# A change to a kernel

A Trainium2 kernel in Tile. Each change is traced through the code before it is run; then its result is given, and at the end why.

## The inputs

From the reference program:

~~~python
D_MODEL = 1024
BATCH = 1
SEQ = 512
DEPTH = 2
DEC_BATCH = 8
DEC_SEQ = 16
PAST_LEN = 512
CHUNK = 64
HEAD_DIM = 64
EPS = 1e-6
A_HEADS = 8
A_WIDTH = A_HEADS * HEAD_DIM
SB_BLOCK = 128
B_HEADS = 4
B_DK = 64
B_DV = 128
B_KW = B_HEADS * B_DK
B_VW = B_HEADS * B_DV
B_GATE_RANK = 16
B_GATE_TEMP = 16.0
GLA_CHUNK = 64
C_HEADS = 16
C_WIDTH = C_HEADS * HEAD_DIM
C_LEFT_CHUNKS = 8
C_WINDOW = C_LEFT_CHUNKS * CHUNK
REL_MIN = -(CHUNK - 1)
REL_MAX = 128
N_REL = REL_MAX - REL_MIN + 1
D_FF = -(-8 * D_MODEL // (3 * 256)) * 256
N_AB = (DEPTH + 1) // 2
N_C = DEPTH // 2
AB_IN = 3 * A_WIDTH + 2 * B_KW + B_VW + B_GATE_RANK + B_VW
AB_OUT = A_WIDTH + B_VW
kernel_name = "hybrid_stickbreak_gla_chunkband_stream_step"
_first_inputs = setup_inputs
_narrow_inputs = setup_inputs
~~~

The reference program's inputs, by name, type and shape:

~~~text
x_prompt: float32 [1, 512, 1024]
x_sample: float32 [8, 16, 1024]
cache_a_k: float32 [1, 8, 512, 8, 64]
cache_a_v: float32 [1, 8, 512, 8, 64]
state_b: float32 [1, 8, 4, 64, 128]
cache_c_k: float32 [1, 8, 512, 16, 64]
cache_c_v: float32 [1, 8, 512, 16, 64]
norm_mix_g: float32 [2, 1024]
norm_ffn_g: float32 [2, 1024]
w_in_ab: float32 [1, 1024, 3088]
w_gate_b: float32 [1, 16, 256]
b_gate_b: float32 [1, 256]
norm_gla_g: float32 [1, 512]
w_out_ab: float32 [1, 1024, 1024]
w_qkv_c: float32 [1, 1024, 3072]
rel_bias_c: float32 [1, 16, 192]
w_out_c: float32 [1, 1024, 1024]
w_ffn_gate: float32 [2, 1024, 2816]
w_ffn_up: float32 [2, 1024, 2816]
w_ffn_down: float32 [2, 2816, 1024]
norm_final_g: float32 [1024]
~~~

## The kernel

This version passes the check below. Parts that the changes do not touch are left out, as marked.

~~~python
from contextlib import ExitStack, contextmanager, nullcontext
import concourse.bass as bass
import concourse.tile as tile
from concourse import mybir
from concourse.masks import make_identity
from concourse._compat import with_exitstack
F32 = mybir.dt.float32
F32R = mybir.dt.float32r
BF16 = mybir.dt.bfloat16
I32 = mybir.dt.int32
AF = mybir.ActivationFunctionType
ALU = mybir.AluOpType
PSUM = bass.MemoryType.PSUM
P = 128
D = 1024
NB = 5
NT = NB * P
SEQ = 512
DB = 8
DS = 16
# ... lines 21 to 29 left out
N5 = 18
NKR = 4
NKT = 2
NVR = 5
NWS = 6
# ... lines 35 to 47 stand in the diff
@with_exitstack
def kernel_body(
    ctx: ExitStack,
    tc: tile.TileContext,
    x_prompt, x_sample, cache_a_k, cache_a_v, state_b, cache_c_k, cache_c_v,
    norm_mix_g, norm_ffn_g, w_in_ab, w_gate_b, b_gate_b, norm_gla_g, w_out_ab,
    w_qkv_c, rel_ext, w_out_c, w_ffn_gate, w_ffn_up, w_ffn_down, norm_final_g,
    y_prompt, y_sample, a_k_prompt, a_v_prompt, a_k_sample, a_v_sample,
    b_state_prompt, b_state_sample, c_k_prompt, c_v_prompt, c_k_sample, c_v_sample,
):
    nc = tc.nc
    const = ctx.enter_context(tc.tile_pool(name="const", bufs=1))
    pool = ctx.enter_context(tc.tile_pool(name="pool", bufs=1))
    small = ctx.enter_context(tc.tile_pool(name="small", bufs=4))
    pps = ctx.enter_context(tc.tile_pool(name="pps", bufs=3, space=PSUM))
# ... lines 63 to 81 stand in the diff
            return pools[where].tile(shape, dt, tag=tag, bufs=bufs, name=name)
        return f
    t5 = tagged("t5", N5)
    kr_ = tagged("kr", NKR, "stage")
    kt_ = tagged("kt", NKT, "stage")
# ... lines 87 to 93 stand in the diff
    znew_ = tagged("znew", 2, "stage")
    kf_ = tagged("kf", 2, "stage")
    gt_ = tagged("gt", NGT, "stage")
    u2_ = tagged("u2", 5, "stage")
# ... lines 98 to 105 stand in the diff
    base = [0]
    @contextmanager
    def priority(p):
        old = tc.cur_priority
        if old >= 0:
            base[0] = old
        tc.cur_priority = p
        yield
        tc.cur_priority = old
    @contextmanager
    def plain():
        old = tc.cur_priority
        tc.cur_priority = base[0]
        yield
        tc.cur_priority = old
# ... lines 121 to 135 left out
    def load_g(i):
        src = (norm_mix_g, norm_ffn_g)[i % 2][i // 2]
# ... lines 138 to 170 left out
    nc.gpsimd.affine_select(
        out=rowm, in_=rowm, pattern=[[DS, DB]], compare_op=ALU.is_ge,
        fill=0.0, base=DS - 1, channel_multiplier=-1,
    )
    xs_flat = x_sample.rearrange("b t d -> (b t) d")
    def x_rows(src_p, src_s, b):
        return src_p[0, b * P:(b + 1) * P, :] if b < 4 else src_s
    last_exp = []
    def rstd_of(xt, sb=None):
        ss = small.tile([P, 2], F32, tag="ss", name="ss")
        for i in range(2):
            j = (sb or ws)([P, 512], "sqj")
            nc.scalar.activation(j, xt[i], AF.Square, scale=1.0 / 32.0, accum_out=ss[:, i:i + 1])
        v = small.tile([P, 1], F32, tag="rv", name="rv")
        r = small.tile([P, 1], F32, tag="rr", name="rr")
        a = small.tile([P, 1], F32, tag="ra", name="ra")
        V = nc.vector
        V.tensor_scalar(v, ss[:, 0:1], ss[:, 1:2], EPS, op0=ALU.add, op1=ALU.add)
        nc.scalar.activation(r, v, AF.Ln)
        last_exp[:] = [nc.scalar.activation(r, r, AF.Exp, scale=-0.5)]
# ... lines 191 to 200 stand in the diff
                nc.tensor.transpose(tp[:, j, :], h[:, j * P:(j + 1) * P], ident)
            for j in range(4):
                c = 4 * i + j
                if len(hT) == 4:
                    d = hT[c // 2][:, c % 2, b * P:(b + 1) * P]
                    if j % 2:
                        nc.vector.tensor_scalar(d, tp[:, j, :], gm[:, gi, c:c + 1], None, op0=ALU.mult)
                    else:
                        nc.scalar.activation(d, tp[:, j, :], AF.Copy, scale=gm[:, gi, c:c + 1])
                    continue
                H = hT[c][:, 0, b * P:(b + 1) * P]
                L = hT[c][:, 1, b * P:(b + 1) * P]
                g = gm[:, gi, c:c + 1]
                nc.scalar.activation(H, tp[:, j, :], AF.Copy, scale=g)
                nc.vector.scalar_tensor_tensor(
                    L, tp[:, j, :], g, H.bitcast(F32), op0=ALU.mult, op1=ALU.subtract)
    def new_hT(nm):
        return [t5([P, 2, NT], f"{nm}{c}", F32R) for c in range(8)]
    def new_fT(nm):
        return [t5([P, 2, NT], f"{nm}{c}") for c in range(4)]
    def load_raw(src, kc, n, name="raw"):
        raw = pool.tile([P, kc, n], F32, tag="raw", bufs=NRAW, name=name)
        nc.sync.dma_start(raw, src.rearrange("(k p) n -> p k n", p=P))
        return raw
    def split(rawv, kc, n):
        H = pool.tile([P, kc, n], F32R, tag="wh", bufs=NHL, name="wh")
        L = pool.tile([P, kc, n], F32R, tag="wl", bufs=NHL, name="wl")
        nc.scalar.copy(H, rawv)
        nc.vector.tensor_sub(L, rawv, H.bitcast(F32))
        return H, L
    def proj_ws(W, c0, hT, evac, n=P):
        raw = load_raw(W[:, c0:c0 + n], 8, n)
        ps = []
        HL = [split(raw[:, 4 * q:4 * q + 4, :], 4, n) for q in range(2)]
        def half(i):
            s = slice(320 * i, 320 * i + 320)
            ps.append(pp([n, 320], f"pw{i}"))
            for k in range(8):
                H, L = HL[k // 4]
                MM(ps[i], lhsT=H[:, k % 4, :], rhs=hT[k][:, 0, s], start=(k == 0), stop=False)
                MM(ps[i], lhsT=H[:, k % 4, :], rhs=hT[k][:, 1, s], start=False, stop=False)
                MM(ps[i], lhsT=L[:, k % 4, :], rhs=hT[k][:, 0, s], start=False, stop=(k == 7))
        half(0)
        half(1)
# ... lines 245 to 251 stand in the diff
            bs = slice(b * P, (b + 1) * P)
            H, L = HL[k]
            MM(ps[b], lhsT=lhs[k][:, 0, bs], rhs=H, start=(k == 0), stop=False)
            MM(ps[b], lhsT=lhs[k][:, 0, bs], rhs=L, start=False, stop=False)
            MM(ps[b], lhsT=lhs[k][:, 1, bs], rhs=H, start=False, stop=(k == K - 1))
        for k0 in range(0, K, kr):
            m = min(kr, K - k0)
            raw = load_raw(W[k0 * P:(k0 + m) * P, c0:c0 + n], m, n)
            for k in range(k0, k0 + m):
                H, L = split(raw[:, k - k0:k - k0 + 1, :], 1, n)
                HL.append((H[:, 0, :], L[:, 0, :]))
                if k < K - tail:
                    for b in range(NB):
                        mms(b, k)
        for b in range(NB):
            for k in range(K - tail, K):
                mms(b, k)
            evac(b, ps[b])
    def proj_as2(W, c0, n, hT, evac, by_block=False, early=False):
        ps = [pp([P, 2, 256], "pm") for _ in range(3)]
        HL = []
        def mms(b, q):
            bs = slice(b * P, (b + 1) * P)
            d = ps[b // 2][:, b % 2, :n]
            H, L = HL[q]
# ... lines 277 to 283 left out
        for k0 in (0, 4):
            with priority(2 * FIRST + 1000) if early else nullcontext():
                raw = load_raw(W[k0 * P:(k0 + 4) * P, c0:c0 + n], 4, n)
# ... lines 287 to 296 left out
    def evac_q(dst, bd):
        def f(ps):
            n1 = SEQ - 320
            for s, src in ((slice(0, 320), ps[0]), (slice(320, SEQ), ps[1][:, :n1])):
                H = dst[:, 0, s]
                nc.scalar.activation(H, src, AF.Copy, scale=0.125)
                nc.vector.scalar_tensor_tensor(
                    dst[:, 1, s], src, 0.125, H.bitcast(F32), op0=ALU.mult, op1=ALU.subtract)
            sv = ps[1][:, n1:].rearrange("p (b t) -> p b t", t=DS)
            for h in range(2):
                r = slice(64 * h, 64 * h + 64)
                nc.scalar.activation(bd[r, :, h, :], sv[r], AF.Copy, scale=0.125)
        return f
    def evac_k(dst, kfd, kout_p, kout_s, hp):
        def f(ps):
            n1 = SEQ - 320
            kf = kf_([P, SEQ], "kf")
            for s, src in ((slice(0, 320), ps[0]), (slice(320, SEQ), ps[1][:, :n1])):
                nc.scalar.copy(kf[:, s], src)
            nc.scalar.copy(kfd, ps[1][:, n1:])
            nc.scalar.copy(dst[:, 0, :], kf)
# ... lines 318 to 328 stand in the diff
            nc.gpsimd.dma_start(
                kout_p.rearrange("(b p) h d -> p b (h d)", p=P)[:, :, cs], kn[:, :4, :])
            nc.gpsimd.dma_start(
                kout_s.rearrange("b t h d -> (b t) (h d)")[:, cs], kn[:, 4, :])
        return f
    def stick_break(n, z, out):
        l = ws([P, n], "l")
        nc.scalar.activation(l, z, AF.Abs)
        nc.scalar.activation(l, l, AF.Exp, scale=-1.0)
        nc.scalar.activation(l, l, AF.Ln, bias=1.0)
        nc.vector.scalar_tensor_tensor(l, z, 0.0, l, op0=ALU.max, op1=ALU.add)
        nc.vector.tensor_tensor_scan(l[:, ::-1], l[:, ::-1], l[:, ::-1], 0.0,
                                     op0=ALU.add, op1=ALU.bypass)
        out = l if out is None else out
        nc.vector.tensor_sub(out, z, l)
        nc.scalar.activation(out, out, AF.Exp)
        return out
    def softmax(n, z, out, bias):
        s = ws([P, n], "s") if out is None else out
# ... lines 348 to 351 left out
        nc.vector.tensor_scalar(m, m, -1.0, None, op0=ALU.mult)
        nc.scalar.activation(s, s, AF.Exp, bias=m, accum_out=tot)
        nc.vector.reciprocal(tot, tot)
        nc.vector.tensor_scalar(s, s, tot, None, op0=ALU.mult)
        return s
    def attend_prompt(qT, kT, v, c0, odst, weights, mask):
# ... lines 358 to 364 stand in the diff
                    MM(zs[h][:, :n], lhsT=qT[r, i, bs], rhs=kT[r, j, :n], start=(i + j == 0),
                       stop=(i == 1 and not mask))
            if mask:
                for z in zs:
                    MM(z[:, bs], lhsT=identb, rhs=mask_a, start=False, stop=True)
# ... lines 370 to 376 stand in the diff
                tv = t[:, :n].rearrange("p (j t) -> p j t", t=P)
                if h == 0:
                    nc.scalar.copy(wT, tv)
                else:
# ... lines 381 to 387 stand in the diff
                       rhs=wTs[h][:, j, :], start=(j == 0), stop=(j == b))
            nc.vector.tensor_copy(odst[:, bs], o)
    def new_key_scores(qbd, kfs, mask):
        zp = zb([P, DB, DS], "znp")
        for b in range(DB):
            for p in range(4):
                MM(zp[32 * p:32 * p + 32, b, :], lhsT=qbd[:, p, b].rearrange("p h t -> p (h t)"),
                   rhs=kfs[:, p, b * DS:(b + 1) * DS], start=True, stop=True, tile_position=(0, 32 * p))
        zn = znew_([P, DB, DS], "zn")
        if mask is None:
            nc.vector.tensor_copy(zn, zp)
# ... lines 399 to 416 stand in the diff
            if j % 2:
                nc.vector.tensor_copy(kt, tp)
            else:
                nc.scalar.copy(kt, tp)
            for p in range(4):
                MM(z[32 * p:32 * p + 32, j * P:(j + 1) * P], lhsT=qbd[:, p, b].rearrange("p h t -> p (h t)"),
                   rhs=kt[:, p, :], start=True, stop=True, tile_position=(0, 32 * p))
        zs = ws([P, 528], "zsb")
# ... lines 425 to 431 stand in the diff
        wT = ws([P, 4, P], "wTs")
        wT4 = w5([P, P], "wT4")
        for j in range(4):
            nc.tensor.transpose(z[:, j * P:(j + 1) * P], w[:, j * P:(j + 1) * P], ident)
        nc.scalar.copy(wT, z.rearrange("p (j t) -> p j t", t=P))
        nc.tensor.transpose(z[:, 0:P], wn.rearrange("p b t -> p (b t)"), ident)
        nc.scalar.copy(wT4, z[:, 0:P])
        o = z[:, P:2 * P]
        for j in range(NB):
            vj = vr[:, j, :] if j < 4 else vnew
            wj = wT[:, j, :] if j < 4 else wT4
            for p in range(4):
                MM(o[32 * p:32 * p + 32, :], lhsT=wj[:, 32 * p:32 * p + 32], rhs=vj[:, p * P:(p + 1) * P],
                   start=(j == 0), stop=(j == NB - 1), tile_position=(0, 32 * p))
        osb = w5([P, P], "osb")
        nc.vector.tensor_copy(osb, o)
        nc.tensor.transpose(z[:, 2 * P:3 * P], osb, ident)
        ot = z[:, 2 * P:3 * P].rearrange("p (a h t) -> p a h t", a=4, h=2)
        for h in range(2):
# ... lines 451 to 563 stand in the diff
            return t
        st = {}
        def copy(ps):
            t = u2_([P, 320], "u2")
            nc.scalar.copy(t, ps)
            return t
# ... lines 570 to 582 stand in the diff
            s2 = weights(s1, A[0][0], ALU.subtract)
            product(Z, s2, "t2", False)
            q7 = copy(Q)
            st["U"] = copy(Z)
            Y = pp([P, 320], "py")
            s4 = weights(A[0][1], s2, ALU.subtract)
            product(Y, s4, "b22")
            product(Z, s1, "t1", False)
            out(0, 1, Z, copy(Y))
            out(1, 1, Z, q7)
# ... lines 593 to 610 stand in the diff
                            silu.append(nc.scalar.activation(sg[m], sg[m], AF.Silu))
                def out_u(m, n, a, b, sg=sg, gt=gt, up=[None, None]):
                    if up[m] is None:
                        up[m] = ws([P, 2, 320], "up")
                    nc.vector.tensor_add(up[m][:, n, :], a, b)
                    g = gt[m].rearrange("p i (n t) -> p i n t", n=2)
                    s = sg[m][:, n, :]
                    nc.vector.tensor_mul(s, s, up[m][:, n, :])
                    nc.scalar.copy(g[:, 0, n, :], s)
# ... lines 620 to 631 stand in the diff
            if gi == len(GROUPS) - 1:
                with tc.issue_after(silu[-1].ins):
                    nc.scalar.preload_act_table_set(LOGSET)
            for half in range(2):
                last = half == 1 and gi == len(GROUPS) - 1
                def ev(b, ps):
                    nc.vector.tensor_add(xt[b][half], xt[b][half], ps)
                    if last:
                        after(b)
                proj_as(l, w_ffn_down[l][c0 * P:(c0 + G) * P, :], 512 * half, 512, gT, ev,
# ... lines 642 to 655 stand in the diff
    W = w_in = w_in_ab[0]
    vt4 = v4([P, D], "vt4")
    va = vp([P, 4, 512], "va")
    vb = vp([P, 4, 512], "vb")
    kfs = kfs_([P, 4, P], "kfsa")
    qbd = t5([P, 4, DB, 2, DS], "qbda")
    nc.gpsimd.memset(qbd, 0.0)
    oT = [None] * 4
    oS = t5([P, 8, P], "oSa")
    def a_pair(p):
        qT = qk([P, 2, SEQ], "qT", F32R)
        kT = qk([P, 2, SEQ], "kT", F32R)
        proj_ws(W, p * P, hT, evac_q(qT, qbd[:, p]))
        proj_ws(W, 512 + p * P, hT, evac_k(kT, kfs[:, p, :], a_k_prompt[0, 0], a_k_sample[0], p))
        return qT, kT
    def a_attend(p, qT, kT):
        if p % 2 == 0:
            oT[p // 2] = t5([P, 2, SEQ], f"oT{p // 2}")
        with priority(FIRST + 10000 * p):
            attend_prompt(qT, kT, va, p * P, oT[p // 2][:, p % 2, :],
                          lambda h, n, z: stick_break(n, z, None), True)
    def values(W, c0, vt, v4s, out_p, out_s, cs, first=False):
        for u in range(2):
            us = slice(256 * u, 256 * u + 256)
            def ev(ps):
                for i in range(2):
                    nc.vector.tensor_copy(vt[:, 2 * i:2 * i + 2, us], ps[i])
                nc.vector.tensor_copy(v4s[:, us], ps[2][:, 0, :])
            proj_as2(W, c0 + 256 * u, 256, hT, ev, by_block=first and u == 0, early=first and u == 0 and W is w_in)
        if out_p is None:
            return
        nc.gpsimd.dma_start(out_p[0, 0].rearrange("(b p) h d -> p b (h d)", p=P)[:, :, cs], vt)
        nc.gpsimd.dma_start(out_s[0].rearrange("b t h d -> (b t) (h d)")[:, cs], v4s)
    msn = const.tile([P, DS], F32, name="msn")
    tp = zb([P, DS], "msnp")
    sel = w5([DS, 8, DS], "sel")
    nc.vector.tensor_copy(sel, ident[:DS, :DS].unsqueeze(1).to_broadcast([DS, 8, DS]))
    mk = w5([DS, DS], "mk")
# ... lines 694 to 706 stand in the diff
        def ev(ps):
            for q in range(2):
                nc.scalar.copy(glrT[:, 320 * q:320 * q + 320], ps[q])
        proj_ws(W, 2560, hT, ev, DS)
        with priority(2 * FIRST):
            for pr in range(2):
                for s in (slice(0, SEQ), slice(SEQ, NT)):
                    up = zb([P, s.stop - s.start], "up")
                    MM(up, lhsT=wgate[:, pr * P:(pr + 1) * P], rhs=glrT[:, s], start=True, stop=True)
                    nc.scalar.activation(X1[pr][:, 0, s], up, AF.Identity, bias=bgate[:, pr:pr + 1])
        return X1
    rst = const.tile([P, NT], BF16, name="rst")
    nc.gpsimd.memset(rst, 1.0)
    nc.gpsimd.memset(rst[:, :SEQ].rearrange("p (c t) -> p c t", t=64)[:, :, 0:1], 0.0)
    nc.gpsimd.memset(rst[:, SEQ:].rearrange("p (c t) -> p c t", t=DS)[:, :, 0:1], 0.0)
    def chunked(ap, n):
        return ap.rearrange("p (c t) -> p c t", t=n)
    def b_qk(pr):
        X0 = t5([P, 2, NT], "X0")
# ... lines 726 to 744 left out
    def b_mix(pr, X0):
# ... lines 746 to 773 left out
        tp = zb([P, 4, P], "kdtp")
# ... lines 775 to 777 left out
        tp = zb([P, P], "kdtp2")
# ... lines 779 to 818 left out
        for h in range(2):
# ... lines 820 to 823 left out
            for b in range(4):
                bs = slice(b * P, (b + 1) * P)
# ... lines 826 to 831 left out
            for b in range(4):
                MM(og[:, b * P:(b + 1) * P], lhsT=head_v(vb, h)[:, b, :], rhs=am[:, b, :],
                   start=True, stop=False)
                for c in range(2):
                    cs = slice(b * P + 64 * c, b * P + 64 * c + 64)
# ... lines 837 to 865 left out
    def step(t):
        k, i = t[0], int(t[1])
        if k == "P":
            a_attend(i, *a_pair(i))
        elif k == "V":
            if i == 0:
                values(W, 1024, va, vt4[:, :512], a_v_prompt, a_v_sample, slice(0, 512), True)
            else:
                values(W, 2048, vb, vt4[:, 512:], None, None, None)
        elif k == "G":
            X1s.extend(b_gates())
        elif k == "K":
            X0[i] = b_qk(i)
        elif k == "M":
            oT[2 + i] = t5([P, 2, SEQ], f"oT{2 + i}")
            with priority(FIRST + MPRI + 10000 * i):
                b_mix(i, X0[i])
        elif k == "R":
            b_r(i)
    X1s = []
# ... lines 886 to 893 stand in the diff
        if not hT2:
            hT2.extend(new_hT("hTc"))
        for i in range(2):
            nc.gpsimd.dma_start(xd[b][:, 512 * i:512 * i + 512], xt[b][i])
        norm_block(xt[b], 2, hT2, b)
    stack.close()
# ... lines 900 to 906 stand in the diff
    qbd = [t5([P, 4, DB, 2, DS], "qbdc") for _ in range(2)]
    for q in qbd:
        nc.gpsimd.memset(q, 0.0)
    kfs = [kfs_([P, 4, P], "kfsc") for _ in range(2)]
    oT = [t5([P, 2, SEQ], f"oTc{i}") for i in range(4)]
    oS = t5([P, 8, P], "oSc")
    relw = rel_ext.shape[1]
    def c_pair(p):
        qT = qk([P, 2, SEQ], "qTc", F32R)
        kT = qk([P, 2, SEQ], "kTc", F32R)
        proj_ws(W, p * P, hT, evac_q(qT, qbd[p // 4][:, p % 4]))
        proj_ws(W, D + p * P, hT, evac_k(kT, kfs[p // 4][:, p % 4, :], c_k_prompt[0, 0], c_k_sample[0], p))
        return qT, kT
    def c_attend(p, qT, kT):
        with priority(FIRST + 200000 + 10000 * p):
            bt = t5([P, 2, SEQ], "bias")
            for h in range(2):
                nc.sync.dma_start(
                    bt[:, h, :], bass.AP(tensor=rel_ext.tensor, offset=(2 * p + h) * relw,
                                         ap=[[1, P], [1, SEQ]]))
            nc.gpsimd.memset(bt[:64, :, :64], NEG)
            attend_prompt(qT, kT, vc[p // 4], (p % 4) * P, oT[p // 2][:, p % 2, :],
                          lambda h, n, z: softmax(n, z, None, bt[:, h, :n][:, ::-1]), False)
# ... lines 930 to 951 stand in the diff
            c_values(half)
        pair = c_pair(p0)
# ... lines 954 to 964 stand in the diff
    def after1(b):
        r = rstd_of(xt[b])
        dst = y_prompt[0, b * P:(b + 1) * P, :] if b < 4 else y_sample.rearrange("b t d -> (b t) d")
        y = t5([P, D], "y")
        for i in range(2):
            s = slice(512 * i, 512 * i + 512)
            nc.vector.scalar_tensor_tensor(y[:, s], xt[b][i], r, gf[:, s], op0=ALU.mult, op1=ALU.mult)
        nc.sync.dma_start(dst, y)
    stack.close()
    with ffn_pools():
        ffn(1, xt, hT, after1)
_INS = ['x_prompt', 'x_sample', 'cache_a_k', 'cache_a_v', 'state_b', 'cache_c_k', 'cache_c_v',
        'norm_mix_g', 'norm_ffn_g', 'w_in_ab', 'w_gate_b', 'b_gate_b', 'norm_gla_g', 'w_out_ab',
        'w_qkv_c', 'rel_bias_c', 'w_out_c', 'w_ffn_gate', 'w_ffn_up', 'w_ffn_down', 'norm_final_g']
_OUTS = [
    ((1, 512, 1024), 'float32'), ((8, 16, 1024), 'float32'),
    ((1, 1, 512, 8, 64), 'float32'), ((1, 1, 512, 8, 64), 'float32'),
# ... lines 982 to 986 left out
def kernel(**inputs):
# ... lines 988 to 994 left out
    for name in _INS:
# ... lines 996 to 999 left out
        args.append(nc.dram_tensor(f"in_{name}_dram", a.shape, _mybir.dt.from_np(a.dtype), kind="ExternalInput").ap())
    for i, (shape, dtype) in enumerate(_OUTS):
        dt = _mybir.dt.from_np(_np.dtype(dtype))
        args.append(nc.dram_tensor(f"out_{i}_dram", shape, dt, kind="ExternalOutput").ap())
# ... lines 1004 to 1007 left out
~~~

## The check

Each version is built for the chip and then run in the instruction-level simulator with its race detector on. The run must end, and the outputs must be finite and agree with the reference within bounds. A version can fail by a data race, a semaphore race, a deadlock, NaN or inf, wrong values, a read of memory that it has not written, or a refusal by the build. The simulator fills memory that was never written with NaN and refuses most reads of bytes that still belong to an earlier tile. Tile gives a tile its slot at its first write; tiles of one tag take their slots in the order in which the code first writes them, while other ready work may be reordered; a deadlock over slots is found when the kernel is built.

## Change 1, to the kernel above

~~~diff
--- before.py
+++ after.py
@@ -35,13 +35,12 @@
 NW5 = 6
 NQK = 4
 NRAW = 2
-NGT = 6
+NGT = 9
 NHL = 4
 TAIL = 4
 ORDER = "V0 P0 G0 P1 K0 V1 M0 P2 K1 R0 M1 R2 P3 R1 R3"
+BANKS = ((1, 2), (2, 1))
 MPRI = 50000
-WHEN = ((20, 20, 20, 20), (4, 8, 12, 15))
-BANKS = (2, 3)
 GROUPS = (6, 6, 6, 4)
 FIRST = -1000000
 LOGSET = "natural_log_exp_and_others"
@@ -63,19 +62,20 @@
     banks = {}
     pools = {"all": pool}
     @contextmanager
-    def mixer_pools(na, nb):
+    def mixer_pools(nt, nb):
         with tc.tile_pool(name="mix", bufs=1, reuse_waits="tile") as m:
             pools["stage"] = m
-            with tc.tile_pool(name="pza", bufs=na, space=PSUM, reuse_waits="tile") as a:
-                with tc.tile_pool(name="pzb", bufs=nb, space=PSUM, reuse_waits="tile") as b:
-                    banks.update(za=a, zb=b)
-                    yield
+            with tc.tile_pool(name="pzz", bufs=1, space=PSUM, reuse_waits="tile") as a:
+                with tc.tile_pool(name="pzt", bufs=nt, space=PSUM, reuse_waits="tile") as t:
+                    with tc.tile_pool(name="pzb", bufs=nb, space=PSUM, reuse_waits="tile") as b:
+                        banks.update(zz=a, zt=t, zb=b)
+                        yield
     @contextmanager
     def ffn_pools():
         with tc.tile_pool(name="ffn", bufs=1, reuse_waits="tile") as m:
             pools["stage"] = m
             with tc.tile_pool(name="pf", bufs=5, space=PSUM, reuse_waits="tile") as a:
-                banks.update(za=a, zb=a)
+                banks.update(zt=a, zb=a)
                 yield
     def tagged(tag, bufs, where="all"):
         def f(shape, name, dt=F32):
@@ -87,7 +87,7 @@
     vr_ = tagged("vr", NVR, "stage")
     ws = tagged("ws", NWS)
     w5 = tagged("w5", NW5, "stage")
-    qk = tagged("qk", NQK)
+    qk = tagged("qk", NQK, "stage")
     vp = tagged("vp", 2, "stage")
     v4 = tagged("v4", 1, "stage")
     kfs_ = tagged("kfs", 2, "stage")
@@ -98,8 +98,11 @@
     sm_ = tagged("sm", 4, "stage")
     def pp(shape, name="pp"):
         return pps.tile(shape, F32, tag="pp", name=name)
-    def za(shape, name="za"):
-        return banks["za"].tile(shape, F32, tag="za", name=name)
+    def zz(name="zz"):
+        t = banks["zz"].tile([P, 2, 512], F32, tag="zz", name=name)
+        return [t[:, 0, :], t[:, 1, :]]
+    def zt(shape, name="zt"):
+        return banks["zt"].tile(shape, F32, tag="zb" if banks["zt"] is banks["zb"] else "zt", name=name)
     def zb(shape, name="zb"):
         return banks["zb"].tile(shape, F32, tag="zb", name=name)
     MM = nc.tensor.matmul
@@ -191,10 +194,10 @@
         V.tensor_scalar(a, r, r, v, op0=ALU.mult, op1=ALU.mult)
         V.tensor_scalar(r, a, -3.0, r, op0=ALU.add, op1=ALU.mult)
         return r
-    def norm_block(xt, gi, hT, b, sb=None, bank=None):
+    def norm_block(xt, gi, hT, b, sb=None):
         r = rstd_of(xt, sb)
         for i in range(2):
-            tp = (bank or za)([P, 4, P], "tp")
+            tp = (zt, zb)[i]([P, 4, P], "tp")
             h = (sb or ws)([P, 512], "h")
             (nc.vector, nc.gpsimd)[i].tensor_scalar(h, xt[i], r, -0.5, op0=ALU.mult, op1=ALU.mult)
             for j in range(4):
@@ -245,7 +248,7 @@
         evac(ps)
     def proj_as(l, W, c0, n, lhs, evac, tail=1):
         K = len(lhs)
-        ps = [pp([P, n], "pn") for _ in range(3)] + [za([P, n], "pn") for _ in range(2)]
+        ps = [pp([P, n], "pn") for _ in range(3)] + [zb([P, n], "pn") for _ in range(2)]
         HL = []
         kr = 2 if n > 340 else 3
         def mms(b, k):
@@ -318,11 +321,11 @@
             nc.vector.tensor_sub(dst[:, 1, :], kf, dst[:, 0, :].bitcast(F32))
             kn = kf_([P, NB, P], "kn")
             with priority(2 * FIRST):
-                tp = zb([P, 4, P], "ktp")
+                tp = zt([P, 4, P], "ktp")
                 for b in range(4):
                     nc.tensor.transpose(tp[:, b, :], kf[:, b * P:(b + 1) * P], ident)
                 nc.vector.tensor_copy(kn[:, :4, :], tp)
-                tp2 = zb([P, P], "ktp2")
+                tp2 = zt([P, P], "ktp2")
                 nc.tensor.transpose(tp2, kfd, ident)
                 nc.vector.tensor_copy(kn[:, 4, :], tp2)
             cs = slice(hp * P, (hp + 1) * P)
@@ -358,7 +361,7 @@
         for b in range(4):
             n = (b + 1) * P
             bs = slice(b * P, n)
-            zs = [za([P, 512], "z") for _ in range(2)]
+            zs = zz("z")
             for i, j in ((0, 0), (0, 1), (1, 0)):
                 for h in range(2):
                     r = slice(64 * h, 64 * h + 64)
@@ -370,7 +373,7 @@
             ws_ = [weights(h, n, zs[h][:, :n]) for h in range(2)]
             wTs, ts = [], []
             for h, w in enumerate(ws_):
-                t = zb([P, 512], "wtp")
+                t = zt([P, 512], "wtp")
                 wT = vr_([P, b + 1, P], "wT")
                 for j in range(b + 1):
                     nc.tensor.transpose(t[:, j * P:(j + 1) * P], w[:, j * P:(j + 1) * P], ident)
@@ -381,7 +384,7 @@
                     nc.vector.tensor_copy(wT, tv)
                 wTs.append(wT)
                 ts.append(t)
-            o = ts[0][:, :P]
+            o = ts[1][:, :P]
             for j in range(b + 1):
                 for h in range(2):
                     MM(o[64 * h:64 * h + 64, :], lhsT=v[:, j, c0 + 64 * h:c0 + 64 * h + 64],
@@ -399,18 +402,17 @@
         else:
             nc.vector.tensor_tensor(zn, zp, mask.unsqueeze(1).to_broadcast([P, DB, DS]), op=ALU.add)
         return zn
-    def attend_sample(ck, cv, b, cs, qbd, zn, vnew, weights, oS):
+    def attend_sample(ck, cv, b, cs, qbd, zn, vnew, weights, oS, z, kttp):
         def rows(src):
             return src[0, b].rearrange("(j p) h d -> p j (h d)", p=P)[:, :, cs]
         vr = vp([P, 4, 512], "vr")
         with plain():
             nc.sync.dma_start(vr, rows(cv))
-        z = za([P, 512], "zs")
         for j in range(4):
             kr = kr_([P, 512], "kr")
             with plain():
                 nc.sync.dma_start(kr, rows(ck)[:, j, :])
-            tp = zb([P, 4, P], "kttp")
+            tp = (zb if kttp[j] == "b" else zt)([P, 4, P], "kttp")
             for p in range(4):
                 nc.tensor.transpose(tp[:, p, :], kr[:, p * P:(p + 1) * P], ident)
             kt = kt_([P, 4, P], "kt")
@@ -425,7 +427,6 @@
         nc.scalar.copy(zs[:, :512], z)
         nc.gpsimd.tensor_copy(zs[:, 512:], zn[:, b, :])
         w = weights(zs)
-        z = zb([P, 512], "zw")
         wn = w5([P, DB, DS], "wn")
         nc.gpsimd.memset(wn, 0.0)
         nc.gpsimd.tensor_copy(wn[:, b, :], w[:, 512:528])
@@ -451,113 +452,98 @@
             r = slice(64 * h, 64 * h + 64)
             nc.vector.tensor_copy(oS[r, :, b * DS:(b + 1) * DS], ot[r, :, h, :])
     oH, oL = [], []
-    def load_x(src, b):
-        t = qk([P, D], "x") if b < 4 else t5([P, D], "x")
+    def load_x(src):
+        t = t5([P, D], "x")
         nc.sync.dma_start(t, src)
         return [t[:, :512], t[:, 512:]]
     def out_split(src, i, s):
         H = oH[i][:, :, s]
         nc.scalar.copy(H, src)
         nc.vector.tensor_sub(oL[i][:, :, s], src, H.bitcast(F32))
-    def out_prompt(W, xt, gi, hT, when):
-        for u in range(4):
-            with priority(when[u]):
-                us = slice(256 * u, 256 * u + 256)
-                ps = [pp([P, 2, 256], "po") for _ in range(2)]
-                HL = []
-                for k0 in (0, 4):
-                    raw = load_raw(W[k0 * P:(k0 + 4) * P, us], 4, 256)
-                    for q in range(2):
-                        HL.append(split(raw[:, 2 * q:2 * q + 2, :], 2, 256))
-                for b2 in range(2):
-                    for q in range(4):
-                        H, L = HL[q]
-                        for b in (2 * b2, 2 * b2 + 1):
-                            bs = slice(b * P, (b + 1) * P)
-                            d = ps[b2][:, b % 2, :]
-                            for i in range(2):
-                                oHc, oLc = oH[q][:, i, bs], oL[q][:, i, bs]
-                                MM(d, lhsT=oHc, rhs=H[:, i, :], start=(q == 0 and i == 0 and b % 2 == 0), stop=False)
-                                MM(d, lhsT=oHc, rhs=L[:, i, :], start=False, stop=False)
-                                MM(d, lhsT=oLc, rhs=H[:, i, :], start=False, stop=(q == 3 and i == 1 and b % 2 == 1))
-                    for b in (2 * b2, 2 * b2 + 1):
-                        x = xt[b][u // 2][:, 256 * (u % 2):256 * (u % 2) + 256]
-                        nc.vector.tensor_add(x, x, ps[b2][:, b % 2, :])
-                        if u == 3:
-                            norm_block(xt[b], gi, hT, b, kf_, pp)
-    def out_sample(W, x4, gi, hT):
-        ps = [za([P, 512], "ps"), zb([P, 512], "ps")]
-        for u in range(2):
-            for k in range(8):
-                raw = kr_([P, 1, 512], "raws")
-                nc.sync.dma_start(raw[:, 0, :], W[k * P:(k + 1) * P, 512 * u:512 * u + 512])
-                H, L = split(raw, 1, 512)
-                H, L = H[:, 0, :], L[:, 0, :]
-                oHc, oLc = oH[k // 2][:, k % 2, SEQ:], oL[k // 2][:, k % 2, SEQ:]
-                MM(ps[u], lhsT=oHc, rhs=H, start=(k == 0), stop=False)
-                MM(ps[u], lhsT=oHc, rhs=L, start=False, stop=False)
-                MM(ps[u], lhsT=oLc, rhs=H, start=False, stop=(k == 7))
-            nc.vector.tensor_add(x4[u], x4[u], ps[u])
-        norm_block(x4, gi, hT, 4)
-    def mixer_end(W, oT, oS, xsrc, gi, hT, sample, when):
+    def out_pass(W, kh, half, x, done=None):
+        HL = []
+        for k0 in (4 * kh, 4 * kh + 2):
+            raw = load_raw(W[k0 * P:(k0 + 2) * P, 512 * half:512 * half + 512], 2, 512)
+            for i in range(2):
+                HL.append(split(raw[:, i:i + 1, :], 1, 512))
+        for b in range(NB):
+            bs = slice(b * P, (b + 1) * P)
+            ps = pp([P, 512], "po")
+            for i in range(4):
+                H, L = HL[i][0][:, 0, :], HL[i][1][:, 0, :]
+                oHc, oLc = oH[2 * kh + i // 2][:, i % 2, bs], oL[2 * kh + i // 2][:, i % 2, bs]
+                MM(ps, lhsT=oHc, rhs=H, start=(i == 0), stop=False)
+                MM(ps, lhsT=oHc, rhs=L, start=False, stop=False)
+                MM(ps, lhsT=oLc, rhs=H, start=False, stop=(i == 3))
+            nc.vector.tensor_add(x[b][half], x[b][half], ps)
+            if done is not None:
+                done(b)
+    def mixer_end(W, oT, oS, xsrc, gi, hT, sample, k0):
         for half in (oH, oL):
-            half[:] = [t5([P, 2, NT], "oHL", F32R) for _ in range(4)]
-        for i in range(4):
-            out_split(oT[i], i, slice(0, SEQ))
-        xt = [load_x(xsrc(b), b) for b in range(4)]
-        sample()
-        out_prompt(W, xt, gi, hT, when)
-        xt.append(load_x(xsrc(4), 4))
-        for i in range(4):
-            out_split(oS[:, 2 * i:2 * i + 2, :], i, slice(SEQ, NT))
-        out_sample(W, xt[4], gi, hT)
-        return xt
+            half[:] = [None] * 4
+        def halves(kh):
+            for i in (2 * kh, 2 * kh + 1):
+                oH[i], oL[i] = [t5([P, 2, NT], "oHL", F32R) for _ in range(2)]
+                out_split(oT[i], i, slice(0, SEQ))
+                out_split(oS[:, 2 * i:2 * i + 2, :], i, slice(SEQ, NT))
+        for st in sample[:4]:
+            st()
+        halves(k0)
+        x = [load_x(xsrc(b)) for b in range(NB)]
+        out_pass(W, k0, 0, x)
+        for st in sample[4:]:
+            st()
+        out_pass(W, k0, 1, x)
+        halves(1 - k0)
+        out_pass(W, 1 - k0, 0, x)
+        out_pass(W, 1 - k0, 1, x, lambda b: norm_block(x[b], gi, hT, b))
+        return x
     def operand(fT):
         n1, n2 = slice(0, 320), slice(320, NT)
-        out = {}
-        def block(nm, srcs):
+        out, t = {}, {}
+        t["b11"] = [fT[kp][:, :, n1] for kp in range(2)]
+        t["b21"] = [fT[2 + kp][:, :, n1] for kp in range(2)]
+        t["b12"] = [fT[kp][:, :, n2] for kp in range(2)]
+        t["b22"] = [fT[2 + kp][:, :, n2] for kp in range(2)]
+        def comb(nm, a, b):
+            t[nm] = []
+            for kp in range(2):
+                x = ws([P, 2, 320], "xs")
+                nc.vector.tensor_sub(x, t[a][kp], t[b][kp])
+                t[nm].append(x)
+        def block(nm, where=t5):
             xs = []
             for kp in range(2):
-                x = t5([P, 2, 2, 320], f"x{nm}", F32R)
-                nc.scalar.copy(x[:, :, 0, :], srcs[kp])
-                nc.vector.tensor_sub(x[:, :, 1, :], srcs[kp], x[:, :, 0, :].bitcast(F32))
+                x = where([P, 2, 2, 320], f"x{nm}", F32R)
+                nc.scalar.copy(x[:, :, 0, :], t[nm][kp])
+                nc.vector.tensor_sub(x[:, :, 1, :], t[nm][kp], x[:, :, 0, :].bitcast(F32))
                 xs.append(x)
             out[nm] = [[xs[k // 2][:, k % 2, i, :] for k in range(4)] for i in range(2)]
-        def comb(a, b):
-            r = []
-            for kp in range(2):
-                t = ws([P, 2, 320], "xs")
-                nc.vector.tensor_sub(t, a[kp], b[kp])
-                r.append(t)
-            return r
-        b11 = [fT[kp][:, :, n1] for kp in range(2)]
-        b21 = [fT[2 + kp][:, :, n1] for kp in range(2)]
-        b12 = [fT[kp][:, :, n2] for kp in range(2)]
-        b22 = [fT[2 + kp][:, :, n2] for kp in range(2)]
-        block("b21", b21)
-        block("b11", b11)
-        t3 = comb(b22, b12)
-        block("t3", t3)
-        t1 = comb(b12, b11)
-        t2 = comb(b22, t1)
-        block("t2", t2)
-        block("b22", b22)
-        block("t1", t1)
-        block("t4", comb(b21, t2))
-        return out
+        return out, comb, block
     def fast_pair(W, c0, X, out):
         r = [pool.tile([P, 4, 256], F32, tag="raw", bufs=NRAW, name="raw"),
              pools["stage"].tile([P, 4, 256], F32, tag="rawf", bufs=2, name="raw")]
         for k in range(2):
             nc.sync.dma_start(r[k], W[512 * k:512 * k + 512, c0:c0 + 256].rearrange("(k p) n -> p k n", p=P))
         A = [[r[k][:, :, P * m:P * m + P] for k in range(2)] for m in range(2)]
-        def product(ps, a, x, first=True):
-            H, L = split(a, 4, P)
+        def product(ps, a, x, first=True, HL=None):
+            H, L = HL or split(a, 4, P)
             for k in range(4):
                 f = dict(skip_group_check=True)
                 MM(ps, lhsT=H[:, k, :], rhs=X[x][0][k], start=(first and k == 0), stop=False, **f)
                 MM(ps, lhsT=H[:, k, :], rhs=X[x][1][k], start=False, stop=False, **f)
                 MM(ps, lhsT=L[:, k, :], rhs=X[x][0][k], start=False, stop=(k == 3), **f)
+        def plain():
+            HL = []
+            def part(n):
+                if n == 0:
+                    HL.extend([split(A[m][k], 4, P) for k in range(2)] for m in range(2))
+                for m in range(2):
+                    ps = zb([P, 320], "pb")
+                    for k in range(2):
+                        product(ps, None, (("b11", "b21"), ("b12", "b22"))[n][k], k == 0, HL[m][k])
+                    out(m, n, ps, None)
+            return part
         def weights(a, b, op):
             t = sm_([P, 4, P], "sw")
             nc.gpsimd.tensor_tensor(t, a, b, op=op)
@@ -570,13 +556,13 @@
         def head():
             st["Y"] = Y = pp([P, 320], "py")
             product(Y, A[0][1], "b21")
-            st["X"] = Z = za([P, 320], "px")
+            st["X"] = Z = zb([P, 320], "px")
             product(Z, A[0][0], "b11")
             st["P"] = copy(Z)
         def body():
             Z = st["X"]
             out(0, 0, st["Y"], st["P"])
-            st["Q"] = Q = za([P, 320], "pq")
+            st["Q"] = Q = zb([P, 320], "pq")
             s3 = weights(A[0][0], A[1][0], ALU.subtract)
             product(Q, s3, "t3")
             s1 = weights(A[1][0], A[1][1], ALU.add)
@@ -593,18 +579,21 @@
         def tail():
             product(st["Q"], A[1][1], "t4", False)
             out(1, 0, st["Q"], st["U"])
-        return head, body, tail
+        return head, body, tail, plain
     def ffn(l, xt, fT, after):
-        X = operand(fT)
+        X, comb, block = operand(fT)
         c0, silu = 0, []
         for gi, G in enumerate(GROUPS):
             gT, mats = [], []
             for c in range(c0, c0 + G, 2):
-                gt = [(t5 if gi % 2 == 0 and c == c0 else gt_)([P, 2, NT], "gT", F32R) for _ in range(2)]
+                gt = [gt_([P, 2, NT], "gT", F32R) for _ in range(2)]
                 gT += gt
                 sg = [ws([P, 2, 320], "sg") for _ in range(2)]
                 def out_g(m, n, a, b, sg=sg, done=[0, 0]):
-                    nc.vector.tensor_add(sg[m][:, n, :], a, b)
+                    if b is None:
+                        nc.scalar.copy(sg[m][:, n, :], a)
+                    else:
+                        nc.vector.tensor_add(sg[m][:, n, :], a, b)
                     done[m] += 1
                     if done[m] == 2:
                         with tc.issue_after(last_exp[0].ins):
@@ -620,12 +609,29 @@
                     nc.vector.tensor_sub(g[:, 1, n, :], s, g[:, 0, n, :].bitcast(F32))
                 for w, o in ((w_ffn_gate, out_g), (w_ffn_up, out_u)):
                     mats.append(fast_pair(w[l], c * P, X, o))
-            for i, (head, body, tail) in enumerate(mats):
-                if i == 0 or not (gi == 0 and i == 1):
+            for i, (head, body, tail, whole) in enumerate(mats):
+                if gi == 0 and i == 0:
+                    part = whole()
+                    block("b11")
+                    block("b21")
+                    part(0)
+                    block("b12", gt_)
+                    block("b22")
+                    part(1)
+                    mats[1][0]()
+                    mats[2][0]()
+                    comb("t3", "b22", "b12")
+                    block("t3")
+                    comb("t1", "b12", "b11")
+                    comb("t2", "b22", "t1")
+                    block("t2")
+                    block("t1")
+                    comb("t4", "b21", "t2")
+                    block("t4", gt_)
+                    continue
+                if gi or i > 2:
                     head()
-                if gi == 0 and i == 0:
-                    mats[1][0]()
-                if i:
+                if i > (gi == 0):
                     mats[i - 1][2]()
                 body()
             mats[-1][2]()
@@ -642,14 +648,14 @@
                         tail=TAIL if last else 1)
             c0 += G
     stack = ExitStack()
-    stack.enter_context(mixer_pools(*BANKS))
+    stack.enter_context(mixer_pools(*BANKS[0]))
     nc.scalar.preload_act_table_set(LOGSET)
     with priority(2 * FIRST):
-        x0 = [load_x(x_rows(x_prompt, xs_flat, 0), 0)]
+        x0 = [load_x(x_rows(x_prompt, xs_flat, 0))]
         load_g(0)
-        x0.append(load_x(x_rows(x_prompt, xs_flat, 1), 1))
+        x0.append(load_x(x_rows(x_prompt, xs_flat, 1)))
     with priority(2 * FIRST + 2000):
-        x0 += [load_x(x_rows(x_prompt, xs_flat, b), b) for b in range(2, NB)]
+        x0 += [load_x(x_rows(x_prompt, xs_flat, b)) for b in range(2, NB)]
     hT = new_hT("hTa")
     for b in range(NB):
         norm_block(x0[b], 0, hT, b)
@@ -694,13 +700,18 @@
     nc.vector.tensor_copy(mk, mask_a[:DS, :DS])
     MM(tp, lhsT=sel.rearrange("p a t -> p (a t)"), rhs=mk, start=True, stop=True)
     nc.vector.tensor_copy(msn, tp)
-    def a_sample():
-        with priority(FIRST + 100000):
-            zn = new_key_scores(qbd, kfs, msn)
-        for b in range(DB):
+    def a_steps():
+        zn, z = [], []
+        def step(b):
+            if b == 0:
+                with priority(FIRST + 100000):
+                    zn.append(new_key_scores(qbd, kfs, msn))
+            if not z:
+                z.extend(zz("zs") + [zt([P, 512], "zs")])
             with priority(FIRST + 100000 + 1000 * (b + 1)):
-                attend_sample(cache_a_k, cache_a_v, b, slice(0, 512), qbd, zn, vt4[:, :512],
-                              lambda zs: stick_break(528, zs, zs), oS[:, :4, :])
+                attend_sample(cache_a_k, cache_a_v, b, slice(0, 512), qbd, zn[0], vt4[:, :512],
+                              lambda zs: stick_break(528, zs, zs), oS[:, :4, :], z.pop(0), "bbbb")
+        return [lambda b=b: step(b) for b in range(DB)]
     def b_gates():
         X1 = [t5([P, 2, NT], "X1") for _ in range(2)]
         glrT = t5([DS, NT], "glrT")
@@ -886,8 +897,7 @@
     for t in ORDER.split():
         step(t)
     hT = new_fT("fT0")
-    xt = mixer_end(w_out_ab[0], oT, oS, lambda b: x_rows(x_prompt, xs_flat, b), 1, hT, a_sample,
-                   [FIRST + 99500 + 1000 * t for t in WHEN[0]])
+    xt = mixer_end(w_out_ab[0], oT, oS, lambda b: x_rows(x_prompt, xs_flat, b), 1, hT, a_steps(), 1)
     xd = tc.dram_tile([NB, P, D], F32, name="xd")
     hT2 = []
     def after0(b):
@@ -900,7 +910,7 @@
     with ffn_pools():
         ffn(0, xt, hT, after0)
     hT = hT2
-    stack.enter_context(mixer_pools(*BANKS))
+    stack.enter_context(mixer_pools(*BANKS[1]))
     W = w_qkv_c[0]
     vt4 = v4([P, D], "vt4c")
     vc = [vp([P, 4, 512], "vc") for _ in range(2)]
@@ -930,22 +940,31 @@
     def c_values(half):
         cs = slice(512 * half, 512 * half + 512)
         values(W, 2 * D + 512 * half, vc[half], vt4[:, cs], c_v_prompt, c_v_sample, cs, half == 0)
-    def c_sample(half):
+    def c_steps(half):
         cs = slice(512 * half, 512 * half + 512)
-        p = FIRST + 300000 + 8000 * half
-        with priority(p):
-            bsam = vr_([P, 528], "bsam")
-            for g in range(8):
-                nc.sync.dma_start(
-                    bsam[16 * g:16 * g + 16, :],
-                    bass.AP(tensor=rel_ext.tensor, offset=(8 * half + g) * relw + 112,
-                            ap=[[1, DS], [1, 528]]))
-            zn = new_key_scores(qbd[half], kfs[half], None)
-        for b in range(DB):
-            with priority(p + 1000 * (b + 1)):
+        st, z = [], []
+        def step(b):
+            if half == 0:
+                z.append(zt([P, 512], "zs"))
+            elif not z:
+                z.extend(zz("zs"))
+            p = FIRST + 200000 + (40000 + 5000 * b + 5500 if half == 0 else 90000 + 1000 * b)
+            if b == 0:
+                with priority(p - 500):
+                    bsam = vr_([P, 528], "bsam")
+                    for g in range(8):
+                        nc.sync.dma_start(
+                            bsam[16 * g:16 * g + 16, :],
+                            bass.AP(tensor=rel_ext.tensor, offset=(8 * half + g) * relw + 112,
+                                    ap=[[1, DS], [1, 528]]))
+                    st.extend((bsam, new_key_scores(qbd[half], kfs[half], None)))
+            bsam, zn = st
+            with priority(p):
                 attend_sample(cache_c_k, cache_c_v, b, cs, qbd[half], zn, vt4[:, cs],
                               lambda zs: softmax(528, zs, zs, bsam[:, ::-1]),
-                              oS[:, 4 * half:4 * half + 4, :])
+                              oS[:, 4 * half:4 * half + 4, :], z.pop(0), "bbbb" if half == 0 else "baba")
+        return [lambda b=b: step(b) for b in range(DB)]
+    steps = []
     for half in range(2):
         p0 = 4 * half
         if half == 0:
@@ -954,11 +973,14 @@
         if half == 1:
             c_values(half)
         c_attend(p0, *pair)
-        for p in range(p0 + 1, p0 + 4):
-            c_attend(p, *c_pair(p))
+        for p in range(p0, p0 + 4):
+            if p > p0:
+                c_attend(p, *c_pair(p))
+            for st in steps[2 * (p - p0):2 * (p - p0) + 2]:
+                st()
+        steps = c_steps(half)
     hT = new_fT("fT1")
-    xt = mixer_end(w_out_c[0], oT, oS, lambda b: xd[b], 3, hT, lambda: [c_sample(h) for h in range(2)],
-                   [FIRST + 299500 + 1000 * t for t in WHEN[1]])
+    xt = mixer_end(w_out_c[0], oT, oS, lambda b: xd[b], 3, hT, steps, 0)
     gf = t5([P, D], "gf")
     nc.sync.dma_start(gf, norm_final_g.unsqueeze(0).to_broadcast([P, D]))
     nc.vector.tensor_scalar(gf, gf, -0.5, None, op0=ALU.mult)
~~~

### Trace

1. Hunks in order:
- Constants: `NGT` 6 to 9, `BANKS` becomes a pair per mixer, `WHEN` goes. `N5 = 18`, `NWS = 6`, `NHL = 4` stay.
- Pools: new PSUM pool `pzz` (one two-bank tile), `zt`, `zb`; `qk` moves to the stage pool.
- `norm_block`, `proj_as`, `evac_k` and `attend_prompt` take their banks from `zt`/`zb`/`zz`; `o` becomes `ts[1]`.
- `attend_sample` receives `z` and reuses it for transposed weights and output.
- `load_x` always uses tag `t5`; `out_pass` and the new `mixer_end` replace `out_prompt`/`out_sample`.
- `operand` returns `comb`, `block`; blocks b12 and t4 go to `gt_`, the others to `t5`; `fast_pair` gains `plain`.
- `ffn` runs matrix 0 of group 0 plainly, interleaved with the blocks.
- `a_steps`, `c_steps` replace the sample functions; calls are adapted.

2. PSUM count. A `zz` tile is 2 x 512 fp32 = 4 KiB per partition, two banks. Mixer 0: pps 3 + zz 2 + zt 1 + zb 2 = 8. Mixer 1: 3 + 2 + 2 + 1 = 8. FFN: 3 + 5 = 8. Each matmul output stays inside one half of `zz`, so in one bank. The Trainium skill's page on PSUM gives eight banks of 2 KiB; the count fits.

3. Does `attend_prompt` hang with one `zt` slot in mixer 0? The tile `t` of head 0 is transposed into, copied to `wT`, and not used again, because `o = ts[1][:, :P]`. Tile `t` of head 1 can then take the slot. In `evac_k`, `tp` is copied out before `tp2` is written. That closes the question.

4. Does reusing `z` in `attend_sample` destroy scores? `nc.scalar.copy(zs[:, :512], z)` reads them before the transposes overwrite `z`, and those depend on `w`, computed from `zs`. `wT` is copied out before the product into `z[:, P:2P]`. Output columns `2P:3P` come after `osb`. No loss.

5. Sample steps and `oS`. In A, `k0 = 1`: `halves(1)` reads `oS[:, 4:8]`, while A's samples write `oS[:, :4]`; `halves(0)` follows all eight steps. In C, the half-0 steps run at p = 4..7, two per trip, eight in all, and `halves(0)` reads their rows; the half-1 steps end before `halves(1)`. In A, b = 0,1 use `zz`, b = 2 `zt`, b = 3 extends again; b = 6,7 use the third `zz`, leaving one `zt` object never written, so it asks for no slot.

6. `out_pass` sums: each pass covers four k chunks, `start=(i == 0)` to `stop=(i == 3)`, and adds to `x[b][half]`. Four passes cover both k halves and both column halves. One pass holds four `wh` and four `wl`, which equals `NHL = 4`.

7. `t5` in mixer_end of A: oT 4, oS, qbd = 6; with oHL 4 and x 5 it is 15. Later oT0, oT1, oS, eight oHL, five x = 16, then 13 plus four fT = 17. It fits in 18.

8. Plain part: `HL` holds four `wh` and four `wl`, all slots, from `part(0)` to `part(1)`; nothing between them splits. b12 is in `gt_`. `out_g` with b None copies into `sg`. Products pair b11/b21 and b12/b22 with A[m][0], A[m][1], which is the right sum. Matrix 0 gets no tail, since `i > (gi == 0)` is false at i = 1; heads 1 and 2 are already called. Closed.

9. `t5` in ffn 0. x 5 + fT 4 = 9. b11: 11, b21: 13, b22: 15, t3: 17. `comb("t1", "b12", "b11")` is the last read of fT[0] and fT[1]: 15. t2: 17. First tile of t1: 18. Second tile of t1 finds nothing free. Does it lock? Its slot can come from fT[2], last read by `comb("t4", "b21", "t2")`, which needs a `ws` slot. `ws` holds sg 2, t1 2, t2 2 = 6 of 6, but t1's first `xs` ends once block t1's first tile is filled. Then t4's first `xs` is written, fT[2] frees, and the second tile gets its slot. With reordering of ready work, ffn 0 gets through, with nothing to spare.

10. `t5` in ffn 1. Before it stands `gf = t5([P, D], "gf")`, written by `nc.sync.dma_start(gf, ...)` and read in `after1` at the very end. So one more slot is held: x 5 + gf 1 + fT 4 = 10. b11: 12, b21: 14, b22: 16, t3: 18. After `comb("t1")` fT[0], fT[1] free: 16. t2: 18. The first tile of t1 needs a nineteenth slot.

11. Can any of the 18 be released? x and gf are needed to the end; b11, b21, b22, t3, t2 by later matrices and groups; fT[2], fT[3] until `comb("t4")`. That comb writes a fresh `ws` tile. `ws` first-write order: sg[0], sg[1] in `part(0)`, t3 two (freed after block t3), t1 two, t2 two, t4 two. Live then: sg 2 + t1 2 + t2 2 = 6 = `NWS`. sg waits for `out_u` of matrix 1, whose body needs X["t1"]. t1's `xs` wait for `block("t1")`. t2's are read by `comb("t4")` itself. Thus block t1 waits for fT[2], fT[2] for comb t4, comb t4 for a `ws` slot, and that slot for block t1. No ready work cuts the cycle.

12. Does the earlier version tell against the count? There x of b < 4 lay in `qk`, so x took one `t5` slot: 1 + gf + 12 + fT[2], fT[3] = 16 before t4, then 18. That fitted; the move of four x tiles to `t5` used the margin.

13. Weighing: banks, data flow and sums close. The slot cycle in ffn 1 holds on every schedule, as tag order fixes who holds the slots. A deadlock found at build is the forecast.

Verdict before the run: it deadlocks (chance of passing: 6 in 100).

### Result

The version deadlocked.

~~~text
DeadlockException: Deadlock detected!
Tile xs_14939 (needed by I-14940, InstTensorTensor from kernel.py::512) is waiting for a slot of tag 'ws' of pool 'pool' (bufs=6); all of that tag's slots are held by sg_14657, sg_14658, xs_14919, xs_14921, xs_14923, xs_14925.
Tile xt1_14933 (needed by I-14934, InstTensorCopy from kernel.py::518) is waiting for a slot of tag 't5' of pool 'pool' (bufs=18); all of that tag's slots are held by fT12_13215, fT13_13216, gf_14642, x_13679, x_13681, x_13683, x_13685, x_13687, xb11_14691, xb11_14694, xb21_14697, xb21_14700, xb22_14777, xb22_14780, xt2_14927, xt2_14930, xt3_14913, xt3_14916.
Tile raw_14687 (needed by I-14689, InstDMACopy from kernel.py::527) is waiting for a slot of tag 'raw' (without tag= or offset=, a tile's tag is its name) of pool 'pool' (bufs=2); all of that tag's slots are held by raw_14675, raw_14683.
Tile raw_14684 (needed by I-14686, InstDMACopy from kernel.py::527) is waiting for a slot of tag 'rawf' of pool 'ffn' (bufs=2); all of that tag's slots are held by raw_14672, raw_14676.
Tile u2_15103 (needed by I-15104, InstTensorCopy from kernel.py::554) is waiting for a slot of tag 'u2' (without tag= or offset=, a tile's tag is its name) of pool 'ffn' (bufs=5); all of that tag's slots are held by u2_14871, u2_14907, u2_14993, u2_14995, u2_15032.
Tile wh_15165 (needed by I-15167, InstTensorCopy from kernel.py::231) is waiting for a slot of tag 'wh' (without tag= or offset=, a tile's tag is its name) of pool 'pool' (bufs=4); all of that tag's slots are held by wh_15016, wh_15043, wh_15126, wh_15148.
Tile py_15147 (needed by I-15152, InstMatmult from kernel.py::533) is waiting for a slot of tag 'pp' of pool 'pps' (bufs=3); all of that tag's slots are held by py_14837, py_14873, py_15107.
Tile sw_15353 (needed by I-15354, InstTensorTensor from kernel.py::549) is waiting for a slot of tag 'sm' of pool 'ffn' (bufs=4); all of that tag's slots are held by sw_15207, sw_15225, sw_15227, sw_15250.
[cut]
~~~

## Trying a fix

Steps 10 and 11 found it: `xt1_14933` is the nineteenth `t5` tile, `gf_14642` among the 18 holders, and `xs_14939` is t4's first `ws` tile. Repair: run `block("t1")` and `comb("t4", "b21", "t2")` before `block("t2")`, needing no extra slot.

~~~diff
--- before.py
+++ after.py
@@ -625,7 +625,7 @@
                     comb("t1", "b12", "b11")
                     comb("t2", "b22", "t1")
-                    block("t2")
                     block("t1")
                     comb("t4", "b21", "t2")
+                    block("t2")
                     block("t4", gt_)
                     continue
~~~

In ffn 1 `t5` stands at 16 after `comb("t1")`; block t1 makes 18 and returns two `ws` slots. `comb("t4")` takes those and frees fT[2] and fT[3], so block t2 ends at 18. The `ws` write order is unchanged. The `y` tiles must wait until the last matrices release the blocks, which precedes `after1`. The remaining risk is a fault in the simulated run that the build deadlock hid. Chance of passing: 82 in 100.

The patched version passed the check.

The run confirms the forecast: `ffn` gets through both calls in the build, and no second fault showed; the patched version was not run on a chip. The patch cures the fault by moving `block("t2")` below two other calls, without an added slot; the second `block` now waits for `comb("t4", "b21", "t2")` to free fT[2] and fT[3], and that comb no longer needs anything that waits for it. It gives up having t2 ready before t1, although `body` uses t2 first. The `t5` tag still fills to 18 in ffn 1, so nothing is spare.

## Why change 1 failed

The deciding rule is that a tile keeps its slot until its last reader, while tiles of one tag are first written in code order. The order of first writes is given with the check, the counts come from the code, and the message names the same holders. So t1's block could not wait for fT[2] and fT[3] when their last reader itself needed slots that only that block gave back.

Before the change, four `x` tiles lay in `qk`, outside `t5`, and that kept slots free for t1.

On a chip. The build stops while the instructions are being ordered, so no program exists and nothing reaches a chip.

The trace in hindsight. The forecast was right. Steps 10 and 11 decided it, and the message bears both out. Step 11's "No ready work cuts the cycle" holds for the code order as it stood; the patched version shows that another order of the same calls does.

Step 12's "16 before t4, then 18" is false in its second number. The old `comb` for t4 is the last reader of fT[2] and fT[3], so after the block 14 + 2 = 16 remain; 18 comes only with the two `gT` tiles that groups 0 and 2 each put in `t5`.

Step 7's 15 and 17 are safe upper bounds: `halves(1)` is the last reader of oT[2] and oT[3], and the last pass reads only the four `oHL` of `halves(1 - k0)`. Its finding that 18 slots suffice stands.

To carry over. When a change moves tiles onto a shared tag or reorders the blocks that use it, count the live tiles at every call of the shared function, including long-lived ones written just before only one call. A full tag alone is no deadlock: follow who frees the next slot, and whether that reader itself needs a slot that comes back only after the waiting tile is written.
